# A change to a kernel

A Trainium2 kernel in Tile for eight cores. Each change is traced through the code before it is run; then its result is given, and at the end why.

## The inputs

From the reference program:

~~~python
D_MODEL = 1024
BATCH = 1
SEQ = 512
DEPTH = 2
CHUNK = 64
EPS = 1e-6
A_HEADS = 4
A_WIDTH = D_MODEL
A_HEAD_DIM = A_WIDTH // A_HEADS
CONV_WIDTH = 4
B_HEADS = 8
B_WIDTH = D_MODEL
B_HEAD_DIM = B_WIDTH // B_HEADS
SB_BLOCK = 128
POOL_WINDOWS = (2, 4, 8, 16)
C_GROUPS = len(POOL_WINDOWS)
C_WIDTH = 2 * D_MODEL
C_GROUP_DIM = C_WIDTH // C_GROUPS
N_EVEN = (DEPTH + 1) // 2
N_ODD = DEPTH // 2
EVEN_SPLITS = [A_WIDTH] * 5 + [A_HEADS] * 2 + [B_WIDTH] * 4
EVEN_IN = sum(EVEN_SPLITS)
EVEN_OUT = A_WIDTH + B_WIDTH
ODD_IN = 2 * C_WIDTH
kernel_name = "hybrid_mlstm_stickbreak_pool_trunk"
_drawn_inputs = setup_float32
def setup_float32(seed: int = 0) -> dict:
    key = jax.random.key(0)
    ks = jax.random.split(key, 14)
    f32 = jnp.float32
    x = jax.random.normal(ks[0], (BATCH, SEQ, D_MODEL), f32)
    pre_norm_g = 1.0 + 0.02 * jax.random.normal(ks[1], (DEPTH, D_MODEL), f32)
    post_norm_g = 1.0 + 0.02 * jax.random.normal(ks[2], (DEPTH, D_MODEL), f32)
    w_in_ab = jax.random.normal(ks[3], (N_EVEN, D_MODEL, EVEN_IN), f32) * D_MODEL ** -0.5
    conv_qk = jax.random.normal(ks[4], (N_EVEN, CONV_WIDTH, 2 * A_WIDTH), f32) * CONV_WIDTH ** -0.5
    bias_i = 0.1 * jax.random.normal(ks[5], (N_EVEN, A_HEADS), f32)
    bias_f = 3.0 + 3.0 * jax.random.uniform(ks[6], (N_EVEN, A_HEADS), f32)
    head_norm_g = 1.0 + 0.02 * jax.random.normal(ks[7], (N_EVEN, A_WIDTH), f32)
    w_out_ab = jax.random.normal(ks[8], (N_EVEN, EVEN_OUT, D_MODEL), f32) * EVEN_OUT ** -0.5
    w_in_c = jax.random.normal(ks[9], (N_ODD, D_MODEL, ODD_IN), f32) * D_MODEL ** -0.5
    pool_w = jax.random.normal(ks[10], (N_ODD, C_GROUPS, C_GROUP_DIM, C_GROUP_DIM), f32) * C_GROUP_DIM ** -0.5
    pool_scale = 1.0 + 0.1 * jax.random.normal(ks[11], (N_ODD, C_WIDTH), f32)
    w_out_c = jax.random.normal(ks[12], (N_ODD, C_WIDTH, D_MODEL), f32) * C_WIDTH ** -0.5
    return {"x": x, "pre_norm_g": pre_norm_g, "post_norm_g": post_norm_g,
            "w_in_ab": w_in_ab, "conv_qk": conv_qk, "bias_i": bias_i, "bias_f": bias_f,
            "head_norm_g": head_norm_g, "w_out_ab": w_out_ab,
            "w_in_c": w_in_c, "pool_w": pool_w, "pool_scale": pool_scale, "w_out_c": w_out_c}
def setup_float32(seed=0):
    import zlib
    import numpy as np
    out = dict(_drawn_inputs(seed))
    spreads = {}
    factors = {'post_norm_g': 2.75, 'bias_i': 8.0, 'head_norm_g': 4.288}
    for name, (base, spread) in spreads.items():
        noise = np.random.default_rng([zlib.crc32(name.encode()), seed]).standard_normal(out[name].shape)
        drawn = base * np.exp(spread * noise) if base else spread * noise
        out[name] = __import__('jax').numpy.asarray(drawn.astype(out[name].dtype))
    for name, factor in factors.items():
        out[name] = (out[name] * factor).astype(out[name].dtype)
    return out
def setup_inputs():
    return {k: jnp.asarray(v).astype(jnp.bfloat16) for k, v in setup_float32(0).items()}
~~~

## The kernel

This version passes the check below. Parts that the changes do not touch are left out, as marked.

~~~python
import numpy as np
import ml_dtypes
import concourse.bass as bass
from concourse import mybir
F32 = mybir.dt.float32
BF16 = mybir.dt.bfloat16
AF = mybir.ActivationFunctionType
OP = mybir.AluOpType
ET = mybir.EngineType
GROUPS = [list(range(8))]
EPS = 1e-6
def input_shard_spec():
    return {}
def _tables():
    p = np.arange(128)
    ident = (p[:, None] == p[None, :]).astype(np.float32)
# ... lines 17 to 20 left out
    pair = ((p[:, None] % 32) == (p[None, :] % 32)).astype(np.float32)
    cb = np.concatenate([ident, negstrict, negones], 1)
    cf = np.concatenate([ident, tri, ones, pair], 1)
# ... lines 24 to 39 left out
def kernel(tc, ins, outs):
    nc = tc.nc
    out = outs[0]
    x = ins["x"]
# ... lines 44 to 49 left out
    with (
        tc.sbuf_pool(name="const", bufs=1) as cp,
        tc.sbuf_pool(name="wts", bufs=1) as wp,
        tc.psum_pool(name="ps", bufs=8) as pp,
        tc.manual_schedule(engines={ET.PE, ET.Activation, ET.DVE, ET.Pool, ET.SP}),
    ):
        def psum(dtype=F32, name="ps"):
            n = 512 if dtype == F32 else 1024
            return pp.tile([128, n], dtype, tag="ps", name=name)
        cb = cp.tile([128, 3 * 128], BF16, name="cb")
        cf = cp.tile([128, 4 * 128], F32, name="cf")
        ident = cb[:, 0:128]
# ... lines 62 to 64 left out
        trif = cf[:, 128:256]
        onesf = cf[:, 256:384]
        pairf = cf[:, 384:512]
        poolT = cp.tile([128, 3, 2, 128], BF16, name="poolT")
        rows_g = cp.tile([8, 128], BF16, name="rows_g")
        rows_c = cp.tile([16, 128], BF16, name="rows_c")
        rows_p = cp.tile([2, 128], BF16, name="rows_p")
        colg = cp.tile([128, 8], F32, name="colg")
        colc = cp.tile([128, 16], F32, name="colc")
        epst = cp.tile([128, 1], F32, name="epst")
        xown = cp.tile([128, 2, 256], BF16, name="xown")
        gvec = cp.tile([128, 3, 256], BF16, name="gvec")
        gate_b = cp.tile([128, 2], BF16, name="gate_b")
        hng = cp.tile([128, 256], BF16, name="hng")
        gT = cp.tile([128, 8, 2, 64], BF16, name="gT")
        h1T = cp.tile([128, 2, 8, 32], BF16, name="h1T")
        g2T = [cp.tile([128, 8, 64], BF16, name="g2T%d" % i) for i in range(2)]
        x2 = cp.tile([128, 2, 256], BF16, name="x2")
        rec1 = cp.tile([128, 8, 2, 64], BF16, name="rec1")
        rec2 = [cp.tile([128, 8, 256], BF16, name="rec2%d" % i) for i in range(2)]
        rec3 = [cp.tile([128, 8, 64], BF16, name="rec3%d" % i) for i in range(2)]
        rec4 = [cp.tile([128, 8, 256], BF16, name="rec4%d" % i) for i in range(2)]
        w_out0 = wp.tile([128, 16, 1024], BF16, name="w_out0")
        w_out1 = wp.tile([128, 16, 1024], BF16, name="w_out1")
        wpc = wp.tile([128, 8, 512], BF16, name="wpc")
        wzc = wp.tile([128, 8, 256], BF16, name="wzc")
        poolw = wp.tile([128, 4, 256], BF16, name="poolw")
        w_in_r = ins["w_in_ab"][0, :, :].rearrange("(j p) c -> p j c", p=128)
# ... lines 93 to 106 stand in the diff
            for _ in range(n):
                nc.tensor.matmul(ps[:], lhsT=idle[:, 0:128], rhs=idle[:], start=True, stop=True)
        nc.vector.memset(idle[:], 0.0)
        keep_clock(5)
        nc.vector.memset(epst[:], EPS)
        nc.scalar.dma_start(out=rows_g[:], in_=ins["pre_norm_g"][0, :].rearrange("(j p) -> j p", p=128))
        nc.sync.dma_start(out=ident, in_=cb_d[:, 0:128])
        load_x(0)
        load_x(1)
        seg0 = p4 * 256 + (pid // 4) * 5128
        nc.sync.dma_start(out=Wv[:, :, 256:264], in_=w_in_r[:, :, 5120:5128])
        nc.sync.dma_start(out=Wv[:, :, 0:256], in_=w_in_r[:, :, bass.ds(seg0 + 2048, 256)])
        load_x(2)
        load_x(3)
# ... lines 121 to 138 stand in the diff
            nc.sync.dma_start(out=poolw[:], in_=ins["pool_w"][0, bass.ds(pid // 2, 1), :, bass.ds((pid % 2) * 256, 256)].rearrange("o (j p) c -> p (o j) c", p=128))
            nc.sync.dma_start(out=rows_p[:], in_=ins["pool_scale"][0, bass.ds(pid * 256, 256)].rearrange("(j p) -> j p", p=128))
            for k in range(0, 16, 4):
                load_w(w_out0, ins["w_out_ab"], k, k + 4)
            for q in range(4):
                sl = slice(32 * q, 32 * q + 32)
                cs = slice(256 * q, 256 * q + 256)
                nc.sync.dma_start(out=xown[sl, :, :], in_=x[0, bass.ds(pid * 64, 64), cs].rearrange("(i t) c -> t i c", i=2))
# ... lines 147 to 153 stand in the diff
                self.tp = [None] * 4
                self.r = sp.tile([128, 4], F32, name="r")
                self.rb = sp.tile([128, 2, 4, 128], BF16, tag="rb", bufs=1, name="rb")
                self.rh = sp.tile([128, 2, 4], BF16, name="rh2")
                self.rbc = sp.tile([128, 512], F32, name="rbc")
            def cols(self):
                rp = psum(BF16)
                nc.tensor.transpose(rp[:, 0:8], rows_g[:], ident[0:8, 0:8])
                nc.vector.tensor_copy(colg[:], rp[:, 0:8])
# ... lines 163 to 174 stand in the diff
                    nc.tensor.transpose(tp[:, j * 128:(j + 1) * 128], xt[:, b, j * 128:(j + 1) * 128], ident)
                self.tp[b] = tp
            def evac(self, b):
                nc.vector.tensor_tensor(
                    hT[:, :, b * 128:(b + 1) * 128], self.tp[b][:].rearrange("p (j t) -> p j t", j=8),
                    colg[:].unsqueeze(2).broadcast_to([128, 8, 128]), OP.mult)
            def row_sb(self):
                nc.vector.tensor_copy(self.rh[:, 0, :], self.r[:])
                nc.vector.tensor_tensor(self.rh[:, 1, :], self.r[:], self.rh[:, 0, :], OP.subtract)
                nc.vector.tensor_copy(self.rb[:, 0, :, :], self.rh[:, 0, :].unsqueeze(2).broadcast_to([128, 4, 128]))
                nc.vector.tensor_copy(self.rb[:, 1, :, :], self.rh[:, 1, :].unsqueeze(2).broadcast_to([128, 4, 128]))
            def row(self):
                ps = psum()
                for b in range(4):
                    for e in range(2):
                        nc.tensor.matmul(ps[:, b * 128:(b + 1) * 128], lhsT=self.rb[:, e, b, :], rhs=ident,
                                         start=(e == 0), stop=(e == 1))
                nc.scalar.copy(self.rbc[:], ps[:])
            def run(self, vproj):
                self.cols()
                keep_clock(2)
                q = [None] * 4
                for b in range(2):
                    self.trans(b)
                    q[b] = self.square(b)
                    self.evac(b)
                    self.recip(b, q[b])
                keep_clock(4)
                q[2] = self.square(2)
                q[3] = self.square(3)
# ... lines 205 to 216 left out
        def proj_fm(seg, cblk):
            ps = psum()
# ... lines 219 to 221 left out
        def branch_a(sp):
            nc.sync.dma_start(out=W[:, :, 4, :], in_=w_in_r[:, :, bass.ds(p4 * 256 + 4096, 256)])
            nc.gpsimd.dma_start(
                out=rows_c[:],
                in_=ins["conv_qk"][0, :, :].rearrange("k (w r) -> (k w) r", w=2)[:, bass.ds(p4 * 256, 256)].rearrange("m (j p) -> m j p", p=128))
            nc.gpsimd.dma_start(out=gate_b[:, 0:1], in_=ins["bias_i"][0, bass.ds(p4, 1)].partition_broadcast(128))
            nc.gpsimd.dma_start(out=gate_b[:, 1:2], in_=ins["bias_f"][0, bass.ds(p4, 1)].partition_broadcast(128))
            nc.gpsimd.dma_start(out=hng[:], in_=ins["head_norm_g"][0, bass.ds(p4 * 256, 256)].partition_broadcast(128))
            nc.gpsimd.dma_start(out=cf[:], in_=cf_d[:, :])
            load_late()
            V = sp.tile([128, 4, 256], BF16, tag="Va", name="V")
# ... lines 233 to 238 left out
            def vproj(b):
                ps = psum()
                for j in range(8):
                    nc.tensor.matmul(ps[:, 0:264], lhsT=hT[:, j, b * 128:(b + 1) * 128], rhs=Wv[:, j, :], start=(j == 0), stop=(j == 7))
                nc.vector.tensor_scalar(gt[:, b, :], ps[:, 256:264], st.r[:, b:b + 1], None, OP.mult)
                nc.scalar.activation(V[:, b, :], ps[:, 0:256], AF.Copy, scale=st.r[:, b:b + 1])
            st.run(vproj)
            rhalf = sp.tile([128, 4], F32, name="rhalf")
            nc.vector.tensor_scalar(rhalf[:], st.r[:], 0.5, None, OP.mult)
            rp = psum(BF16)
            nc.tensor.transpose(rp[:, 0:16], rows_c[:], ident[0:16, 0:16])
            nc.vector.tensor_copy(colc[:], rp[:, 0:16])
            def sm(name, n=4):
                return sp.tile([128, n], F32, tag=name, name=name)
            ig = sm("ig"); fx = sm("fx"); spf = sm("spf"); spx = sm("spx")
            cC = sm("cC"); aa = sm("aa"); Mp = sm("Mp"); fl = sm("fl"); flr = sm("flr")
            bias32 = sm("bias32", 2)
            nc.vector.tensor_copy(bias32[:], gate_b[:])
            nc.vector.tensor_scalar(fx[:], gt[:, :, bass.ds(p4 + 4, 1)].rearrange("p b o -> p (b o)"), bias32[:, 1:2], None, OP.add)
            nc.vector.tensor_scalar(ig[:], gt[:, :, bass.ds(p4, 1)].rearrange("p b o -> p (b o)"), bias32[:, 0:1], None, OP.add)
            nc.scalar.activation(spf[:], fx[:], AF.Softplus, scale=-1.0)
            nc.vector.memset(spx[:, 0:1], 0.0)
            for b in range(1, 4):
                nc.vector.tensor_tensor(spx[:, b:b + 1], spx[:, b - 1:b], spf[:, b - 1:b], OP.add)
# ... lines 263 to 267 left out
            def conv_mm(w, c, after=None):
# ... lines 269 to 271 left out
                u = sp.tile([128, 512], F32, tag="u", bufs=2, name="u")
                nc.vector.tensor_tensor(u[:], ps[:], st.rbc[:], OP.mult)
                a = sp.tile([128, 512], F32, tag="acc", bufs=4, name="acc")
                nc.scalar.activation(a[:], u[:], AF.Copy, scale=tap(w, c, 3))
                t0 = None
                if (w, c) != (0, 1):
                    t0 = sp.tile([128, 512], F32, tag="t0", bufs=2, name="t0")
                    nc.gpsimd.tensor_scalar(t0[:], u[:], tap(w, c, 0), None, OP.mult)
                acc[w, c] = (a, u, t0)
            def conv_taps(w, c):
                a, ps, t0 = acc[w, c]
                for k in ((2, 1) if t0 else (2, 1, 0)):
                    sh = 3 - k
                    nc.vector.scalar_tensor_tensor(a[:, sh:], ps[:, 0:512 - sh], tap(w, c, k), a[:, sh:], OP.mult, OP.add)
                if t0:
                    nc.gpsimd.tensor_tensor(a[:, 3:], a[:, 3:], t0[:, 0:509], OP.add)
            def conv_act(w, c):
                nc.scalar.activation(qk[:, w * 2 + c, :], acc[w, c][0][:], AF.Silu)
            conv_mm(1, 0)
            conv_taps(1, 0)
            pc = psum()
            abw = sp.tile([128, 4, 128], F32, tag="rb", bufs=1, name="abw")
            conv_mm(1, 1, lambda: (
                nc.tensor.matmul(pc[:, 0:4], lhsT=trif, rhs=spf[:], start=True, stop=False),
                nc.tensor.matmul(pc[:, 0:4], lhsT=onesf, rhs=spx[:], start=False, stop=True),
                nc.vector.tensor_copy(cC[:], pc[:, 0:4]),
                nc.vector.tensor_tensor(aa[:], cC[:], ig[:], OP.add),
                nc.vector.tensor_copy(abw[:], aa[:].unsqueeze(2).broadcast_to([128, 4, 128]))))
            conv_taps(1, 1)
            conv_mm(0, 0)
            abc_ps = psum()
            for b in range(4):
                nc.tensor.matmul(abc_ps[:, b * 128:(b + 1) * 128], lhsT=abw[:, b, :], rhs=identf, start=True, stop=True)
            Mbc = sp.tile([128, 512], F32, tag="Mbc", name="Mbc")
            nc.vector.tensor_tensor_scan(Mbc[:], abc_ps[:], zero1[:].broadcast_to([128, 512]), 0.0, OP.max, OP.max)
            Wt = []
            for s in range(4):
                n = 512 - 128 * s
                wt = sp.tile([128, n], F32, tag="Wt%d" % s, name="wt")
                nc.scalar.activation(wt[:], Mbc[:, s * 128:], AF.Exp, bias=aa[:, s:s + 1], scale=-1.0)
                Wt.append(wt)
            conv_taps(0, 0)
            conv_mm(0, 1)
            so = sp.tile([128, 4, 256], BF16, tag="so", name="so")
            zg = sp.tile([128, 4, 256], BF16, tag="zg", name="zg")
            def oz_mm(b):
                ps = psum()
                for j in range(8):
                    nc.tensor.matmul(ps[:], lhsT=hT[:, j, b * 128:(b + 1) * 128], rhs=W[:, j, 3:5, :], start=(j == 0), stop=(j == 7))
                return ps
            def oz_act(b, ps):
# ... lines 323 to 330 stand in the diff
                nc.vector.scalar_tensor_tensor(jk[:], Mbc[:, b * 128:(b + 1) * 128], 1.0, identf, OP.mult, OP.mult, accum_out=Mp[:, b:b + 1])
            nc.vector.tensor_tensor(flr[:], cC[:], Mp[:], OP.subtract)
            nc.scalar.activation(fl[:], flr[:], AF.Exp)
            conv_taps(0, 1)
            for wt in Wt:
                nc.gpsimd.affine_select(out=wt[:, 0:128], in_=wt[:, 0:128], pattern=[[1, 128]], compare_op=OP.is_ge, fill=0.0, base=0, channel_multiplier=-1)
            conv_act(1, 0)
            conv_act(1, 1)
# ... lines 339 to 353 stand in the diff
                ps = psum()
                for c in range(2):
                    nc.tensor.matmul(ps[:, 0:n], lhsT=qk[:, 2 + c, s * 128:(s + 1) * 128], rhs=qk[:, c, s * 128:], start=(c == 0), stop=(c == 1))
# ... lines 357 to 404 stand in the diff
                    nc.vector.tensor_copy(dst, src)
                else:
                    nc.scalar.copy(dst, src)
        def branch_b(sp):
            nc.gpsimd.dma_start(out=cf[:], in_=cf_d[:, :])
            load_late()
            V = sp.tile([128, 4, 256], BF16, tag="Va", name="Vb")
            qk = sp.tile([128, 4, 512], BF16, tag="qk", name="qkb")
            sz = sp.tile([128, 2, 512], BF16, tag="sz", name="sz")
            S32 = [[None] * 4, [None] * 4]
            ZP = [[None] * 4, [None] * 4]
            SBm = [[None] * 4, [None] * 4]
            AA = [[None] * 4, [None] * 4]
            ZN = []
            st = Start(sp)
            def vproj(b):
                ps = psum()
                for j in range(8):
                    nc.tensor.matmul(ps[:, 0:256], lhsT=hT[:, j, b * 128:(b + 1) * 128], rhs=Wv[:, j, 0:256], start=(j == 0), stop=(j == 7))
                nc.scalar.activation(V[:, b, :], ps[:, 0:256], AF.Copy, scale=st.r[:, b:b + 1])
            def q_proj(h):
                ps = proj_fm(0, h)
                nc.vector.scalar_tensor_tensor(qk[:, h, :], ps[:], 128.0 ** -0.5, st.rbc[:], OP.mult, OP.mult)
            def k_proj(h):
                ps = proj_fm(1, h)
                nc.vector.tensor_tensor(qk[:, 2 + h, :], ps[:], st.rbc[:], OP.mult)
            def scores(h):
                for k in range(4):
                    n = 512 - 128 * k
                    ps = psum()
                    nc.tensor.matmul(ps[:, 0:n], lhsT=qk[:, 2 + h, k * 128:(k + 1) * 128], rhs=qk[:, h, k * 128:], start=True, stop=False, skip_group_check=True)
                    ZP[h][k] = ps
            def softplus(h):
                for k in (3, 2, 1, 0):
                    n = 512 - 128 * k
                    s32 = sp.tile([128, n], F32, tag="s32%d" % k, bufs=2, name="s32")
                    nc.scalar.activation(s32[:], ZP[h][k][:, 0:n], AF.Softplus)
                    S32[h][k] = s32
                    sb = sp.tile([128, n], BF16, tag="sb%d" % k, bufs=2, name="sb")
# ... lines 444 to 458 left out
            def expo(h):
                for k in (3, 2, 1, 0):
                    n = 512 - 128 * k
                    a = sp.tile([128, n], BF16, tag="A%d" % k, bufs=2, name="a")
# ... lines 463 to 465 left out
            def attend(h):
                po = psum()
                for k in range(4):
                    nc.tensor.matmul(po[:, k * 128:512], lhsT=V[:, k, h * 128:(h + 1) * 128], rhs=AA[h][k][:], start=(k == 0), stop=(k == 3), skip_group_check=True)
                nc.vector.scalar_tensor_tensor(
                    gT[:, :, h, :], po[:].rearrange("p (s t) -> p s t", s=8), 0.5, sz[:, h, :].rearrange("p (s t) -> p s t", s=8), OP.mult, OP.mult)
            def zproj(h):
                ps = proj_fm(3, h)
                zn = sp.tile([128, 512], F32, tag="zn", bufs=2, name="zn")
                nc.vector.tensor_tensor(zn[:], ps[:], st.rbc[:], OP.mult)
                ZN.append(zn)
            def zact(h):
                th = sp.tile([128, 512], F32, tag="th", bufs=2, name="th")
                nc.scalar.activation(th[:], ZN[h][:], AF.Tanh, scale=0.5)
                nc.vector.scalar_tensor_tensor(sz[:, h, :], th[:], 1.0, ZN[h][:], OP.add, OP.mult)
            st.run(vproj)
            q_proj(0)
            k_proj(0)
            q_proj(1)
            scores(0)
            softplus(0)
            k_proj(1)
            cums(0)
            sub(0)
            scores(1)
            softplus(1)
            zproj(0)
            expo(0)
            cums(1)
            sub(1)
            zact(0)
            zproj(1)
            expo(1)
# ... lines 499 to 504 stand in the diff
        with cmp.Else():
            with tc.tile_pool(name="arm_a", bufs=1) as sp:
                branch_a(sp)
        arm.__exit__(None, None, None)
        with tc.tile_pool(name="tail", bufs=1) as sp:
            def alltoall(dst, src, i):
                inc = cc.remote_dma_broadcast_einops(
                    dst[:].rearrange("p r c t -> p r (c t)"), src[:].rearrange("p s c t -> p s (c t)"),
                    remote_sem=cc.sems[i], rearrange="R p S f -> S p R f")
                cc.wait_inc(cc.sems[i], inc, acquire=[dst[:]])
            def allgather(dst, src, i):
                inc = cc.remote_dma_broadcast_einops(dst[:], src, remote_sem=cc.sems[i], repeat="R p f -> S p R f")
                cc.wait_inc(cc.sems[i], inc, acquire=[dst[:]])
# ... lines 518 to 553 stand in the diff
                    for c in range(4):
                        nc.tensor.matmul(ps[:, 256 * e:256 * e + 256], lhsT=wpT[:, c, (j + e) * 128:(j + e + 1) * 128], rhs=poolw[:, c, :],
                                         start=(c == 0), stop=(c == 3))
                return ps
            def fold_ev(j, ps, vec):
                src = ps[:].rearrange("p (e c) -> p e c", e=2)
                if vec:
# ... lines 561 to 578 stand in the diff
            nc.vector.tensor_copy(psc[:], rp[:, 0:2])
# ... lines 580 to 629 stand in the diff
                    h1T[:, i, :, :].rearrange("p (q f) t -> p f q t", f=2),
# ... lines 631 to 677 stand in the diff
            def zproj(i, c, ps, o):
                for j in range(8):
                    nc.tensor.matmul(ps[:, o:o + 256], lhsT=wzc[:, j, c * 128:(c + 1) * 128], rhs=hall[i][:, :, j, :],
                                     start=(j == 0), stop=(j == 7), skip_group_check=True)
            def mproj(i):
                ps = psum()
                for b in range(2):
                    for j in range(8):
                        for q in range(4):
                            nc.tensor.matmul(ps[32 * q:32 * q + 32, 256 * b:256 * b + 256], lhsT=hall[i][:, 4 * b + q, j, :], rhs=wf[:, j, :],
                                             start=(j == 0), stop=(j == 7), tile_position=(0, 32 * q), skip_group_check=True)
                return ps
            def pool(ps, c, i, o):
                for b in range(2):
                    m = msb[:, i, b, c * 128:(c + 1) * 128]
                    if i == 0:
                        nc.tensor.matmul(ps[:, 256 * c + 128 * b:256 * c + 128 * b + 128], lhsT=m, rhs=poolT[:, b, o, :],
                                         start=(b == 0 and c == 0), stop=False, skip_group_check=True)
                    else:
                        n = 96 if o == 0 and b == 1 else 128
                        off = 256 * c + 128 * b + (32 if o == 0 else 0)
                        nc.tensor.matmul(ps[:, off:off + n], lhsT=m, rhs=poolT[:, 2, 1 - o, 0:n],
                                         start=False, stop=True, skip_group_check=True)
            def gated(i):
                for c in range(2):
                    nc.vector.scalar_tensor_tensor(
                        g2T[i][:, :, 32 * c:32 * c + 32], pps[i][:, 256 * c:256 * c + 256].rearrange("p (r t) -> p r t", r=8),
                        psc[:, c:c + 1], szs[:, i, c, :].rearrange("p (r t) -> p r t", r=8), OP.mult, OP.mult)
                alltoall2(rec3[i], g2T[i], 3 + i)
            z0 = psum()
            for c in range(2):
                zproj(0, c, z0, 256 * c)
            nc.scalar.activation(szs[:, 0, :, :], z0[:].rearrange("p (c t) -> p c t", c=2), AF.Silu)
            m0 = mproj(0)
            nc.vector.tensor_copy(msb[:, 0, :, :], m0[:].rearrange("p (b c) -> p b c", b=2))
            m1 = mproj(1)
            for b in range(2):
                nc.scalar.copy(msb[:, 1, b, :], m1[:, 256 * b:256 * b + 256])
            pps = [psum() for _ in range(2)]
            for o in range(2):
                for c in range(2):
                    pool(pps[o], c, 0, o)
            z1 = [psum() for _ in range(2)]
            for o in range(2):
                for c in range(2):
                    pool(pps[o], c, 1, o)
            gated(0)
            zproj(1, 0, z1[0], 0)
            zproj(1, 1, z1[1], 0)
# ... lines 727 to 741 stand in the diff
                    nc.sync.dma_start(
# ... lines 743 to 758 stand in the diff
~~~

## The check

Each version is built for the chip and then run in the instruction-level simulator with its race detector on. The run must end, and the outputs must be finite and agree with the reference within bounds. A version can fail by a data race, a semaphore race, a deadlock, NaN or inf, wrong values, a read of memory that it has not written, or a refusal by the build. The simulator fills memory that was never written with NaN and refuses most reads of bytes that still belong to an earlier tile. Tile gives a tile its slot at its first write; tiles of one tag take their slots in the order in which the code first writes them, while other ready work may be reordered; a deadlock over slots is found when the kernel is built.

## Change 1, to the kernel above

~~~diff
--- before.py
+++ after.py
@@ -93,14 +93,14 @@
         arm = tc.tile_pool(name="arm", bufs=1)
         sp = arm.__enter__()
         hT = sp.tile([128, 8, 512], BF16, name="hT")
-        xt = sp.tile([128, 4, 1024], BF16, name="xt")
+        xt = wp.tile([128, 4, 1024], BF16, name="xt")
         W = sp.tile([128, 8, 5, 256], BF16, name="W")
         Wv = sp.tile([128, 8, 264], BF16, name="Wv")
         def load_x(b):
             nc.sync.dma_start(out=xt[:, b, :], in_=x[0, b * 128:(b + 1) * 128, :])
-        def warm_sqrt(pool):
+        def warm(pool, func):
             t = pool.tile([128, 1], F32, tag="warm", bufs=1, name="warm")
-            nc.scalar.activation(t[:], epst[:], AF.Sqrt)
+            nc.scalar.activation(t[:], epst[:], func)
         idle = cp.tile([128, 512], BF16, name="idle")
         def keep_clock(n):
             ps = psum()
@@ -121,18 +121,27 @@
         for seg in (1, 0, 3):
             nc.sync.dma_start(out=W[:, :, seg, :], in_=w_in_r[:, :, bass.ds(seg0 + seg * 1024, 256)])
         nc.gpsimd.dma_start(out=cb[:, 128:384], in_=cb_d[:, 128:384])
-        warm_sqrt(cp)
+        warm(cp, AF.Softplus)
         cctx = tc.collective(
             replica_groups=GROUPS, sems=7,
             shared_outs=[rec1[:], rec2[0][:], rec2[1][:], rec3[0][:], rec3[1][:], rec4[0][:], rec4[1][:]])
         cc = cctx.__enter__()
-        def rstd(sp, ss, n, name, m=1):
-            q = sp.tile([128, m], F32, tag="q" + name, bufs=4, name="q")
-            nc.scalar.activation(q[:], ss, AF.Sqrt, bias=epst[:], scale=1.0 / n)
-            r = sp.tile([128, m], F32, tag="r" + name, bufs=4, name="r")
-            return q, r
+        def inv_sqrt(dst, src, add):
+            nc.gpsimd.tensor_scalar(dst, src, add, -0.5, OP.add, OP.pow)
         def load_w(dst, src, k0, k1):
             nc.sync.dma_start(out=dst[:, k0:k1, :], in_=src[0, k0 * 128:k1 * 128, :].rearrange("(k p) c -> p k c", p=128))
+        def fold_t(j):
+            tp = psum(BF16)
+            for e in range(2):
+                for c in range(4):
+                    o = (e * 4 + c) * 128
+                    nc.tensor.transpose(tp[:, o:o + 128], wpc[:, j + e, c * 128:(c + 1) * 128], ident)
+            dstv = wpT[:, :, j * 128:(j + 2) * 128].rearrange("p c (e d) -> p e c d", e=2)
+            srcv = tp[:].rearrange("p (e c d) -> p e c d", e=2, c=4)
+            if j % 4:
+                nc.vector.tensor_copy(dstv, srcv)
+            else:
+                nc.scalar.copy(dstv, srcv)
         def load_late():
             nc.gpsimd.dma_start(out=poolT[:], in_=pool_d[bass.ds(pid // 2, 1), :, :].rearrange("o p f -> p (o f)"))
             nc.sync.dma_start(out=wpc[:], in_=ins["w_in_c"][0, :, bass.ds((pid // 2) * 512, 512)].rearrange("(j p) c -> p j c", p=128))
@@ -147,7 +156,6 @@
                 nc.sync.dma_start(out=gvec[sl, 0:2, :], in_=ins["post_norm_g"][:, cs].partition_broadcast(32))
                 nc.sync.dma_start(out=gvec[sl, 2, :], in_=ins["pre_norm_g"][1, cs].partition_broadcast(32))
             nc.sync.dma_start(out=wzc[:], in_=ins["w_in_c"][0, :, bass.ds(pid * 256 + 2048, 256)].rearrange("(j p) c -> p j c", p=128))
-            load_w(w_out1, ins["w_out_c"], 0, 3)
         class Start:
             def __init__(self, sp):
                 self.sp = sp
@@ -163,12 +171,10 @@
             def square(self, b):
                 junk = self.sp.tile([128, 1024], BF16, tag="junk", bufs=1, name="junk")
                 ss = self.sp.tile([128, 1], F32, tag="ss", bufs=4, name="ss")
-                nc.scalar.activation(junk[:], xt[:, b, :], AF.Square, accum_out=ss[:])
-                q = self.sp.tile([128, 1], F32, tag="qx", bufs=4, name="q")
-                nc.scalar.activation(q[:], ss[:], AF.Sqrt, bias=epst[:], scale=1.0 / 1024)
-                return q
+                nc.scalar.activation(junk[:], xt[:, b, :], AF.Square, scale=1.0 / 32, accum_out=ss[:])
+                return ss
             def recip(self, b, q):
-                nc.vector.reciprocal(self.r[:, b:b + 1], q[:])
+                inv_sqrt(self.r[:, b:b + 1], q[:], EPS)
             def trans(self, b):
                 tp = psum(BF16)
                 for j in range(8):
@@ -323,8 +329,6 @@
                 nc.scalar.activation(so[:, b, :], ps[:, 0:256], AF.Tanh, scale=rhalf[:, b:b + 1])
                 nc.scalar.activation(zg[:, b, :], ps[:, 256:512], AF.Silu, scale=st.r[:, b:b + 1])
                 nc.gpsimd.tensor_tensor(zg[:, b, :], zg[:, b, :], hng[:], OP.mult)
-            def so_fix(b):
-                nc.vector.tensor_scalar(so[:, b, :], so[:, b, :], 0.5, 0.5, OP.mult, OP.add)
             ozp = [oz_mm(0)]
             for b in range(4):
                 jk = sp.tile([128, 128], F32, tag="jk", bufs=1, name="jk")
@@ -339,15 +343,12 @@
             conv_act(0, 0)
             conv_act(0, 1)
             oz_act(0, ozp[0])
-            so_fix(0)
             ozp.append(oz_mm(1))
             oz_act(1, ozp[1])
-            so_fix(1)
             ozp.append(oz_mm(2))
             oz_act(2, ozp[2])
             ozp.append(oz_mm(3))
             oz_act(3, ozp[3])
-            warm_sqrt(sp)
             P = []
             for s in range(4):
                 n = 512 - 128 * s
@@ -357,48 +358,43 @@
                 pt = sp.tile([128, n], BF16, tag="P%d" % s, name="pt")
                 nc.vector.scalar_tensor_tensor(pt[:], ps[:, 0:n], 0.0625, Wt[s][:], OP.mult, OP.mult)
                 P.append(pt)
-            so_fix(2)
-            so_fix(3)
-            keep_clock(3)
+            keep_clock(2)
+            nps = []
+            def num(b):
+                ps = psum()
+                for s in range(b + 1):
+                    nc.tensor.matmul(ps[:, 0:256], lhsT=P[s][:, (b - s) * 128:(b - s + 1) * 128], rhs=V[:, s, :], start=(s == 0), stop=(s == b))
+                nps.append(ps)
+            for b in range(3):
+                num(b)
             pd = psum()
             for b in range(4):
                 for s in range(b + 1):
                     nc.tensor.matmul(pd[:, b:b + 1], lhsT=P[s][:, (b - s) * 128:(b - s + 1) * 128], rhs=ones1[:], start=(s == 0), stop=(s == b))
-            dm = sm("dm"); dn = sm("dn"); rd = sm("rd")
-            nc.vector.scalar_tensor_tensor(dm[:], pd[:, 0:4], -1.0, fl[:], OP.mult, OP.max)
-            nc.vector.tensor_tensor(dn[:], pd[:, 0:4], dm[:], OP.max)
-            nc.vector.reciprocal(rd[:], dn[:])
-            nps = []
-            for b in range(4):
-                ps = psum()
-                for s in range(b + 1):
-                    nc.tensor.matmul(ps[:, 0:256], lhsT=P[s][:, (b - s) * 128:(b - s + 1) * 128], rhs=V[:, s, :], start=(s == 0), stop=(s == b))
-                nps.append(ps)
-            keep_clock(6)
-            ss2 = sm("ss2")
-            qh = sm("qh")
-            rh = sm("rh")
+            num(3)
+            keep_clock(2)
+            fold_t(0)
+            dm = sm("dm"); dn = sm("dn"); e4 = sm("e4"); ss2 = sm("ss2"); rh = sm("rh")
             hz = []
             for b in range(4):
                 ha = sp.tile([128, 256], F32, tag="ha", bufs=4, name="ha")
-                nc.vector.scalar_tensor_tensor(ha[:], nps[b][:, 0:256], rd[:, b:b + 1], so[:, b, :], OP.mult, OP.mult)
+                nc.vector.scalar_tensor_tensor(ha[:], so[:, b, :], 1.0, nps[b][:, 0:256], OP.add, OP.mult)
                 hj = sp.tile([128, 256], F32, tag="hj", bufs=1, name="hj")
-                nc.scalar.activation(hj[:], ha[:], AF.Square, accum_out=ss2[:, b:b + 1])
+                nc.scalar.activation(hj[:], ha[:], AF.Square, scale=1.0 / 16, accum_out=ss2[:, b:b + 1])
                 z = sp.tile([128, 256], BF16, tag="hz", bufs=4, name="hz")
-                (nc.vector if b == 3 else nc.gpsimd).tensor_tensor(z[:], ha[:], zg[:, b, :], OP.mult)
+                (nc.vector if b >= 2 else nc.gpsimd).tensor_tensor(z[:], ha[:], zg[:, b, :], OP.mult)
                 hz.append(z)
-                if b % 2:
-                    nc.scalar.activation(qh[:, b - 1:b + 1], ss2[:, b - 1:b + 1], AF.Sqrt, bias=epst[:], scale=1.0 / 256)
+                if b == 1:
+                    nc.vector.scalar_tensor_tensor(dm[:], pd[:, 0:4], -1.0, fl[:], OP.mult, OP.max)
+                    nc.vector.tensor_tensor(dn[:], pd[:, 0:4], dm[:], OP.max)
+                    nc.vector.scalar_tensor_tensor(e4[:], dn[:], 4.0 * EPS, dn[:], OP.mult, OP.mult)
             for b in range(4):
-                if b % 2 == 0:
-                    nc.vector.reciprocal(rh[:, b:b + 2], qh[:, b:b + 2])
+                inv_sqrt(rh[:, b:b + 1], ss2[:, b:b + 1], e4[:, b:b + 1])
                 ya = sp.tile([128, 256], BF16, tag="ya", bufs=4, name="ya")
                 nc.vector.tensor_scalar(ya[:], hz[b][:], rh[:, b:b + 1], None, OP.mult)
                 tp = psum(BF16)
                 for c in range(2):
                     nc.tensor.transpose(tp[:, c * 128:(c + 1) * 128], ya[:, c * 128:(c + 1) * 128], ident)
-                if b % 2:
-                    keep_clock(2)
                 src = tp[:, 0:256].rearrange("p (c s t) -> p c s t", c=2, s=2)
                 dst = gT[:, 2 * b:2 * b + 2, :, :].rearrange("p s c t -> p c s t")
                 if b == 3:
@@ -499,6 +495,8 @@
             attend(0)
             zact(1)
             attend(1)
+            fold_t(0)
+        wpT = xt
         with tc.If(pid >= 4) as cmp:
             with tc.tile_pool(name="arm_b", bufs=1) as sp:
                 branch_b(sp)
@@ -518,36 +516,22 @@
             def alltoall2(dst, src, i):
                 inc = cc.remote_dma_broadcast_einops(dst[:], src[:], remote_sem=cc.sems[i], rearrange="R p S f -> S p R f")
                 cc.wait_inc(cc.sems[i], inc, acquire=[dst[:]])
-            def square(src, name):
+            def square(src, ss):
                 jk = sp.tile([128, 256], BF16, tag="rjk", bufs=2, name="rjk")
-                ss = sp.tile([128, 1], F32, name="ss_" + name)
-                nc.scalar.activation(jk[:], src, AF.Square, accum_out=ss[:])
-                return ss
-            def rnorm(ss, name):
+                nc.scalar.activation(jk[:], src, AF.Square, scale=1.0 / 32, accum_out=ss)
+            def pairs(src):
                 ps = psum()
-                nc.tensor.matmul(ps[:, 0:1], lhsT=pairf, rhs=ss[:], start=True, stop=True)
-                q, r = rstd(sp, ps[:, 0:1], 1024, name)
-                nc.vector.reciprocal(r[:], q[:])
-                return r
+                n = src.shape[1]
+                nc.tensor.matmul(ps[:, 0:n], lhsT=pairf, rhs=src, start=True, stop=True)
+                t = sp.tile([128, n], F32, tag="prs%d" % n, bufs=2, name="prs")
+                nc.vector.tensor_copy(t[:], ps[:, 0:n])
+                return t[:]
             def out_proj(ps, lhs, w, ks, first, last):
                 for k in ks:
                     for q in range(4):
                         nc.tensor.matmul(ps[32 * q:32 * q + 32, 0:256], lhsT=lhs(k), rhs=w[:, k, 256 * q:256 * q + 256],
                                          start=(k == first), stop=(k == last), tile_position=(0, 32 * q), skip_group_check=True)
-            wpT = sp.tile([128, 4, 1024], BF16, name="wpT")
             wf = sp.tile([128, 8, 256], BF16, name="wf")
-            def fold_t(j):
-                tp = psum(BF16)
-                for e in range(2):
-                    for c in range(4):
-                        o = (e * 4 + c) * 128
-                        nc.tensor.transpose(tp[:, o:o + 128], wpc[:, j + e, c * 128:(c + 1) * 128], ident)
-                dstv = wpT[:, :, j * 128:(j + 2) * 128].rearrange("p c (e d) -> p e c d", e=2)
-                srcv = tp[:].rearrange("p (e c d) -> p e c d", e=2, c=4)
-                if j % 4:
-                    nc.vector.tensor_copy(dstv, srcv)
-                else:
-                    nc.scalar.copy(dstv, srcv)
             def fold_mm(j, es=(0, 1), ps=None):
                 ps = ps or psum()
                 for e in es:
@@ -561,18 +545,19 @@
                     nc.vector.tensor_copy(wf[:, j:j + 2, :], src)
                 else:
                     nc.scalar.copy(wf[:, j:j + 2, :], src)
-            warm_sqrt(sp)
+            warm(sp, AF.Silu)
             alltoall(rec1, gT, 0)
             gate = sp.tile([1, 6], BF16, name="gate")
             nc.sync.dma_start(out=gate[:, 0:2], in_=rec1[0:1, 0, 0, 0:2])
-            for k in range(3, 9, 2):
+            for k in range(0, 6, 2):
                 load_w(w_out1, ins["w_out_c"], k, k + 2)
             Sx = sp.tile([128, 2], F32, name="Sx")
             for i in range(2):
                 jk = sp.tile([128, 256], BF16, tag="rjk", bufs=2, name="rjk")
-                nc.scalar.activation(jk[:], xown[:, i, :], AF.Square, accum_out=Sx[:, i:i + 1])
-            for j in range(0, 8, 2):
+                nc.scalar.activation(jk[:], xown[:, i, :], AF.Square, scale=1.0 / 32, accum_out=Sx[:, i:i + 1])
+            for j in range(2, 8, 2):
                 fold_t(j)
+            f0 = fold_mm(0)
             rp = psum(BF16)
             nc.tensor.transpose(rp[:, 0:2], rows_p[:], ident[0:2, 0:2])
             psc = sp.tile([128, 2], F32, name="psc")
@@ -580,50 +565,44 @@
             x1 = [sp.tile([128, 256], F32, name="x1%d" % i) for i in range(2)]
             lhs1 = [lambda k, i=i: rec1[:, k // 2, k % 2, 32 * i:32 * i + 32] for i in range(2)]
             y1 = [psum() for _ in range(2)]
-            S = [sp.tile([128, 2], F32, name="S%d" % i) for i in range(2)]
-            ra = [None] * 2
-            pX = psum()
-            nc.tensor.matmul(pX[:, 0:2], lhsT=pairf, rhs=Sx[:], start=True, stop=True)
+            S = [sp.tile([128, 3], F32, name="S%d" % i) for i in range(2)]
+            yg = [sp.tile([128, 256], F32, name="yg%d" % i) for i in range(2)]
+            hy = [sp.tile([128, 256], BF16, name="hy%d" % i) for i in range(2)]
+            hx = [sp.tile([128, 256], BF16, name="hx%d" % i) for i in range(2)]
+            for i in range(2):
+                nc.vector.tensor_tensor(hx[i][:], xown[:, i, :], gvec[:, 2, :], OP.mult)
             negx = sp.tile([128, 2], F32, name="negx")
             biasx = sp.tile([128, 2], F32, name="biasx")
-            nc.vector.tensor_scalar(negx[:], pX[:, 0:2], -1.0, None, OP.mult)
-            nc.vector.tensor_scalar(biasx[:], pX[:, 0:2], 1.0 / 1024, EPS, OP.mult, OP.add)
-            yg = [sp.tile([128, 256], F32, name="yg%d" % i) for i in range(2)]
-            h1 = [sp.tile([128, 256], BF16, name="h1%d" % i) for i in range(2)]
+            def xsums():
+                ps = pairs(Sx[:])
+                nc.vector.tensor_scalar(negx[:], ps, -1.0, None, OP.mult)
+                nc.vector.tensor_scalar(biasx[:], ps, EPS, None, OP.add)
             def sums(i):
+                square(y1[i][:, 0:256], S[i][:, 0:1])
                 nc.vector.tensor_tensor(yg[i][:], y1[i][:, 0:256], gvec[:, 0, :], OP.mult)
+                square(yg[i][:], S[i][:, 1:2])
                 jv = sp.tile([128, 256], F32, tag="jv", bufs=1, name="jv")
-                nc.vector.scalar_tensor_tensor(jv[:], yg[i][:], 2.0, xown[:, i, :], OP.mult, OP.mult, accum_out=S[i][:, 1:2])
-            def sums_act(i):
-                jk = sp.tile([128, 256], BF16, tag="rjk", bufs=2, name="rjk")
-                nc.scalar.activation(jk[:], yg[i][:], AF.Square, accum_out=S[i][:, 0:1])
-            def rn1(i, sa):
-                ps = psum()
-                nc.tensor.matmul(ps[:, 0:1], lhsT=pairf, rhs=sa[:], start=True, stop=True)
-                q, r = rstd(sp, ps[:, 0:1], 1024, "a%d" % i)
-                return q, r
+                nc.vector.scalar_tensor_tensor(jv[:], yg[i][:], 2.0 / 1024, xown[:, i, :], OP.mult, OP.mult, accum_out=S[i][:, 2:3])
+                nc.vector.tensor_tensor(hy[i][:], yg[i][:], gvec[:, 2, :], OP.mult)
+            def norms(i, ps):
+                t = sp.tile([128, 4], F32, name="t%d" % i)
+                r = t[:, 0:1]
+                inv_sqrt(r, ps[:, 0:1], EPS)
+                nc.gpsimd.tensor_scalar(t[:, 1:2], ps[:, 1:2], r, ps[:, 2:3], OP.mult, OP.add)
+                nc.gpsimd.tensor_scalar(t[:, 2:3], t[:, 1:2], r, negx[:, i:i + 1], OP.mult, OP.max)
+                inv_sqrt(t[:, 3:4], t[:, 2:3], biasx[:, i:i + 1])
+                dx = sp.tile([128, 128], BF16, tag="dx", bufs=2, name="dx")
+                dy = sp.tile([128, 128], BF16, tag="dy", bufs=2, name="dy")
+                nc.vector.tensor_scalar(dx[:], ident, t[:, 3:4], None, OP.mult)
+                nc.vector.tensor_scalar(dy[:], ident, t[:, 3:4], r, OP.mult, OP.mult)
+                return r, dx, dy
             def add1(i, r):
-                nc.vector.scalar_tensor_tensor(x1[i][:], yg[i][:], r[:], xown[:, i, :], OP.mult, OP.add)
-            def rn2(i, r):
-                ps = psum()
-                nc.tensor.matmul(ps[:, 0:2], lhsT=pairf, rhs=S[i][:], start=True, stop=True)
-                t = sp.tile([128, 2], F32, name="t%d" % i)
-                nc.vector.tensor_scalar(t[:, 0:1], ps[:, 0:1], r[:], ps[:, 1:2], OP.mult, OP.add)
-                nc.vector.tensor_scalar(t[:, 1:2], t[:, 0:1], r[:], negx[:, i:i + 1], OP.mult, OP.max)
-                q = sp.tile([128, 1], F32, name="qb%d" % i)
-                nc.scalar.activation(q[:], t[:, 1:2], AF.Sqrt, bias=biasx[:, i:i + 1], scale=1.0 / 1024)
-                r2 = sp.tile([128, 1], F32, name="rb%d" % i)
-                return q, r2
-            def gain(i):
-                nc.vector.tensor_tensor(h1[i][:], x1[i][:], gvec[:, 2, :], OP.mult)
-            def diag(i, r):
-                dg = sp.tile([128, 128], BF16, tag="dg", bufs=2, name="dg")
-                nc.vector.tensor_scalar(dg[:], ident, r[:], None, OP.mult)
-                return dg
-            def send1_mm(i, dg):
+                nc.vector.scalar_tensor_tensor(x1[i][:], yg[i][:], r, xown[:, i, :], OP.mult, OP.add)
+            def send1_mm(i, dx, dy):
                 tp = psum()
                 for f in range(2):
-                    nc.tensor.matmul(tp[:, f * 128:(f + 1) * 128], lhsT=h1[i][:, f * 128:(f + 1) * 128], rhs=dg[:], start=True, stop=True)
+                    nc.tensor.matmul(tp[:, f * 128:(f + 1) * 128], lhsT=hx[i][:, f * 128:(f + 1) * 128], rhs=dx[:], start=True, stop=False)
+                    nc.tensor.matmul(tp[:, f * 128:(f + 1) * 128], lhsT=hy[i][:, f * 128:(f + 1) * 128], rhs=dy[:], start=False, stop=True)
                 return tp
             def send1(i, tp):
                 nc.scalar.copy(
@@ -631,47 +610,35 @@
                     tp[:, 0:256].rearrange("p (f q t) -> p f q t", f=2, q=4))
                 allgather(rec2[i], h1T[:, i, :, :].rearrange("p j t -> p (j t)"), 1 + i)
             out_proj(y1[0], lhs1[0], w_out0, range(16), 0, 15)
-            sa0 = square(y1[0][:, 0:256], "a0")
-            out_proj(y1[1], lhs1[1], w_out0, range(6), 0, 15)
-            qa0, ra0 = rn1(0, sa0)
+            fold_ev(0, f0, False)
             sums(0)
-            sums_act(0)
-            nc.vector.reciprocal(ra0[:], qa0[:])
-            add1(0, ra0)
-            out_proj(y1[1], lhs1[1], w_out0, range(6, 11), 0, 15)
-            qb0, rb0 = rn2(0, ra0)
-            gain(0)
-            out_proj(y1[1], lhs1[1], w_out0, range(11, 16), 0, 15)
-            nc.vector.reciprocal(rb0[:], qb0[:])
-            dg0 = diag(0, rb0)
-            sa1 = square(y1[1][:, 0:256], "a1")
-            f0 = fold_mm(0, (0,))
-            tp0 = send1_mm(0, dg0)
+            out_proj(y1[1], lhs1[1], w_out0, range(10), 0, 15)
+            xsums()
+            ps0 = pairs(S[0][:])
+            out_proj(y1[1], lhs1[1], w_out0, range(10, 16), 0, 15)
+            r0, dx0, dy0 = norms(0, ps0)
+            f1 = fold_mm(2, (0,))
+            tp0 = send1_mm(0, dx0, dy0)
+            sums(1)
             send1(0, tp0)
             nc.sync.dma_start(out=gate[:, 2:4], in_=rec2[0][0:1, 0, 0:2])
-            load_w(w_out1, ins["w_out_c"], 9, 10)
-            sums(1)
-            qa1, ra1 = rn1(1, sa1)
-            sums_act(1)
-            fold_mm(0, (1,), f0)
-            nc.vector.reciprocal(ra1[:], qa1[:])
-            add1(1, ra1)
-            fold_ev(0, f0, False)
-            f1 = fold_mm(2)
-            qb1, rb1 = rn2(1, ra1)
-            gain(1)
-            nc.vector.reciprocal(rb1[:], qb1[:])
-            dg1 = diag(1, rb1)
+            load_w(w_out1, ins["w_out_c"], 6, 7)
+            fold_mm(2, (1,), f1)
+            f2 = fold_mm(4, (0,))
+            ps1 = pairs(S[1][:])
+            fold_mm(4, (1,), f2)
+            r1, dx1, dy1 = norms(1, ps1)
             fold_ev(2, f1, False)
-            f2 = fold_mm(4)
             f3 = fold_mm(6)
-            tp1 = send1_mm(1, dg1)
+            tp1 = send1_mm(1, dx1, dy1)
             send1(1, tp1)
             nc.sync.dma_start(out=gate[:, 4:6], in_=rec2[1][0:1, 0, 0:2])
-            for k in range(10, 16, 2):
-                load_w(w_out1, ins["w_out_c"], k, k + 2)
+            for k in range(7, 16, 3):
+                load_w(w_out1, ins["w_out_c"], k, k + 3)
             fold_ev(4, f2, True)
             fold_ev(6, f3, True)
+            add1(0, r0)
+            add1(1, r1)
             szs = sp.tile([128, 2, 2, 256], F32, name="szs")
             msb = sp.tile([128, 2, 2, 256], BF16, name="msb")
             hall = [rec2[i][:].rearrange("p r (j t) -> p r j t", j=8) for i in range(2)]
@@ -727,15 +694,19 @@
             for c in range(2):
                 nc.scalar.activation(szs[:, 1, c, :], z1[c][:, 0:256], AF.Silu)
             gated(1)
-            warm_sqrt(sp)
             y2 = [psum() for _ in range(2)]
             lhs2 = [lambda k, i=i: rec3[i][:, k // 2, 32 * (k % 2):32 * (k % 2) + 32] for i in range(2)]
-            def fin(i, r):
+            def fin(i):
+                ss = sp.tile([128, 1], F32, name="ss%d" % i)
+                square(y2[i][:, 0:256], ss[:])
                 y = sp.tile([128, 256], F32, tag="yf", bufs=2, name="yf")
                 nc.vector.tensor_tensor(y[:], y2[i][:, 0:256], gvec[:, 1, :], OP.mult)
-                return y
-            def send2(i, yg, r):
-                nc.vector.scalar_tensor_tensor(x2[:, i, :], yg[:], r[:], x1[i][:], OP.mult, OP.add)
+                return y, ss
+            def send2(i, y, ss):
+                ps = pairs(ss[:])
+                r = sp.tile([128, 1], F32, name="rf%d" % i)
+                inv_sqrt(r[:], ps, EPS)
+                nc.vector.scalar_tensor_tensor(x2[:, i, :], y[:], r[:], x1[i][:], OP.mult, OP.add)
                 allgather(rec4[i], x2[:, i, :], 5 + i)
             def store(i):
                 for q in range(4):
@@ -743,16 +714,12 @@
                         out=out[0, :, 256 * q:256 * q + 256].rearrange("(r i t) c -> i t r c", r=8, i=2)[i],
                         in_=rec4[i][32 * q:32 * q + 32, :, :])
             out_proj(y2[0], lhs2[0], w_out1, range(16), 0, 15)
-            sc0 = square(y2[0][:, 0:256], "c0")
-            yf0 = fin(0, None)
+            f = fin(0)
             out_proj(y2[1], lhs2[1], w_out1, range(6), 0, 15)
-            rc0 = rnorm(sc0, "c0")
-            send2(0, yf0, rc0)
+            send2(0, *f)
             out_proj(y2[1], lhs2[1], w_out1, range(6, 16), 0, 15)
-            sc1 = square(y2[1][:, 0:256], "c1")
-            yf1 = fin(1, None)
-            rc1 = rnorm(sc1, "c1")
-            send2(1, yf1, rc1)
+            f = fin(1)
+            send2(1, *f)
             store(0)
             store(1)
         cctx.__exit__(None, None, None)
~~~

### Trace

1. The diff, hunk by hunk.
 - `xt` moves from pool `arm` to pool `wts`; `warm_sqrt` becomes `warm(pool, func)`.
 - `rstd` goes. `inv_sqrt` (Pool, add then pow) arrives, and `fold_t` moves to the top level.
 - `load_late` loses rows 0 to 2 of `w_out1`.
 - `Start.square` returns a scaled `ss`; `recip` uses Pool.
 - `so_fix` goes. Branch A's tail is rewritten: `nps`, `pd`, new `e4`, division folded into the norm.
 - Both branches call `fold_t(0)`, and `wpT = xt`.
 - Tail: `square`, `pairs`, `sums`, `norms`, `send1_mm` with `dx`/`dy`, new `hx`/`hy`, `w_out1` ranges, `fin`/`send2`.

2. `xt` and `wpT` share bytes. Can a fold write land while `xt` is still being read? `load_x` fills it before the If. Inside each arm `trans(b)` (PE) and `square(b)` (ACT) read it through `st.run`, and only then does the arm reach `fold_t(0)`, whose `nc.scalar.copy(dstv, srcv)` writes columns 0:256 of all four rows. It is the same tile object, so the write-after-read edges are recorded. Tail folds j=2,4,6 write 256:1024 after the If. j=0 is written in both arms, so `fold_mm(0)` finds its bytes whichever arm ran. The name `wpT` is bound before the If calls either function.

3. Sources of `fold_t(0)`: `wpc` is filled by `load_late()` in each arm before `st.run`; `ident` is loaded at the start. The BF16 transposes use o = 0,128,...,896, 1024 two-byte elements, one 2 KiB bank.

4. Space. During an arm the 8 KiB of `xt` only changes pool. In the tail it stays, and the old 8 KiB `wpT` is gone. `hx`, `hy`, `dx`, `dy` add 1 KiB + 1 KiB + 1 KiB in place of `h1` and `dg`, about 1.5 KiB net. No sum is needed.

5. Are Pool operands legal? The Trainium skill's PSUM page states that GpSimd cannot touch PSUM. `recip` reads `ss` (SBUF); branch A reads `ss2` and `e4` (SBUF). `pairs` ends with `nc.vector.tensor_copy(t[:], ps[:, 0:n])` and returns `t[:]`, so `norms` and `send2` hand Pool SBUF operands. `negx` and `biasx` are SBUF too. The pointer scalars are all F32 [128,1]. Whether pow exists on Pool the Trainium skill does not say; nothing printed refuses it. Its base is a mean square plus a positive term, hence positive.

6. Branch A arithmetic. `so` holds tanh(x/2), so `(so + 1) * num` is 2·dn times the old value h. The square with scale 1/16 gives 4dn²·mean(h²); `e4` is dn·4EPS·dn. The inverse root is rsqrt(mean h² + EPS)/(2dn), which cancels the factor exactly. dn is at least `fl`, an exponential, so it is positive. `zg` multiplies after the square, as before.

7. Order inside branch A. Vector writes `dm`, `dn`, `e4` at b=1, after `ha` 0 and 1, and Pool's first `inv_sqrt` follows z(0), z(1) and needs `e4` and `ss2` column 0. Vector z(2), z(3) precede every `ya`. Does any engine wait on something behind itself? ACT does the fold copy, then squares; the fold copy needs only PE transposes; PE reaches the `ya` transposes last. No cycle.

8. PSUM slots there: three `nps`, `pd`, `nps[3]`, `keep_clock`, the fold tile make at most seven live. Those of the four `tp` that find no free slot need earlier tiles such as `nps` and the fold tile released, by Vector and ACT instructions that depend only on PE work already issued. In branch B `fold_t(0)` follows `attend(1)`, when the score tiles have had their last readers queued.

9. `w_out1` coverage: range(0,6,2) gives 0-2, 2-4, 4-6; then 6-7; then 7-10, 10-13, 13-16. All sixteen rows are written before `out_proj(y2[0])`.

10. Tail norm. Scale 1/32 makes each square sum a share of the mean over 1024; `pairf` adds the four partitions equal modulo 32. For i=0: t0 = r = (mean y² + EPS)^-0.5; t1 = mean(yg²)·r + 2·mean(yg·x); t2 = max(t1·r, -mean x²); t3 = (t2 + mean x² + EPS)^-0.5. That is the norm of r·yg + x. `S[i]` columns 0 and 1 come from ACT, column 2 from Vector; all three are written before `pairs(S[i][:])`.

11. `send1_mm`: per half f, `hx` by diag(t3) starts, `hy` by diag(t3·r) adds, giving (x + r·yg)·g·t3. The second half's `start=True` clears the bank's bits; does it lose half 0? That group has finished, and the PSUM page states that only bits are cleared, not data. It closes.

12. Tail slots in first-write order: fold 2, 4, 6, f0, rp, y1[0], y1[1], psx, ps0, f1, tp0, f2, ps1, f3, tp1. Even with a strict ring of eight, f2 (12th) waits for f0, released by `fold_ev(0)` early on ACT; f3 (14th) waits for y1[0], released by `sums(0)`; tp1 (15th) waits for y1[1], released by `sums(1)`, which stands before `send1(0)`. Next z0 waits psx, m1 waits f1, pps[1] waits f2, released by Vector `fold_ev(4)`. None of the releasers needs a later PE instruction.

13. Do two live tiles fall on one tag? `t0` and `t1` matter because `r0` is read by `add1(0, r0)` after `norms(1)`. Lists such as `x1` and `g2T` with distinct `name=` in pools of one buffer show that the name is the tag, so these are separate slots. `prs3`, `prs1`, `dx`, `dy` have two buffers and two uses each.

14. y1 is read by ACT `square` and Vector `tensor_tensor`, a same-bank pair on two engines; both are accesses to one tile, which Tile serializes. Collectives: Pool does `norms(1)` after the first allgather's send; every core has sent index 0 before that point, so even a blocking wait on Pool is satisfied.

15. Weighing. No fault was established. The riskiest new access is the fold copy into `xt` inside the arms, closed by the preceding tracked reads in `st.run`; the remaining uncertainty is the pow on Pool. The forecast is that the version passes.

Verdict before the run: it passes the check (chance of passing: 85 in 100).

### Result

The version was refused by the build.

~~~text
AssertionError: tensor_scalar on nc.gpsimd: op0=add and op1=pow must each be one of bypass, add, subtract, mult, max, min, is_equal, is_gt, is_ge, is_le, is_lt, the Pool engine's TENSOR_SCALAR op set (neuron-cc: NCC_IXCG966 "Instruction engine check failed (Pool)"; a bit-vector op pair is a Vector-engine-only form there, NCC_IBIR766). not_equal and the bit-vector ops run on nc.vector.tensor_scalar; divide, pow, mod and abs_max on neither engine's tensor_scalar
~~~

## Trying a fix

The build refuses `nc.gpsimd.tensor_scalar` with op0=add and op1=pow: the Pool set in the message lacks pow, and its last sentence puts pow on neither engine's `tensor_scalar`. The one printed line with that pair is the body of `inv_sqrt`, which change 1 added in place of the `AF.Sqrt` activations and `nc.vector.reciprocal`. `recip`, branch A's `rh`, both roots in `norms` and `send2` all reach it; moving it to Vector would not help, since pow is on neither engine's `tensor_scalar`. The other new Pool `tensor_scalar` calls, in `norms`, use mult, add and max, which are allowed. A repair must give (src + add)^-0.5 with a number or a [128,1] operand as `add`. Doing it inside `inv_sqrt` mends every caller and keeps the scaled squares, `e4` and the folded division.

~~~diff
--- before.py
+++ after.py
@@ -128,5 +128,6 @@
         cc = cctx.__enter__()
         def inv_sqrt(dst, src, add):
-            nc.gpsimd.tensor_scalar(dst, src, add, -0.5, OP.add, OP.pow)
+            nc.scalar.activation(dst, src, AF.Sqrt, bias=epst[:] if isinstance(add, float) else add, scale=1.0)
+            nc.vector.reciprocal(dst, dst)
         def load_w(dst, src, k0, k1):
             nc.sync.dma_start(out=dst[:, k0:k1, :], in_=src[0, k0 * 128:k1 * 128, :].rearrange("(k p) c -> p k c", p=128))
~~~

Sqrt with a bias followed by a Vector reciprocal gives the same value, and the original kernel used both instructions. `epst` holds EPS; `e4` and `biasx` are F32 columns fit to be a bias. No tile is added, and the in-place reciprocal depends only on the preceding root. ACT and Vector gain waits, all on instructions written earlier, so no cycle should form. The remaining risk is a second fault that the refusal hid, in slots or in the rewritten norms. Chance of passing: 85 in 100.

The patched version passed the check.

The run confirms that the build accepts the root without pow and that the outputs agree within bounds; the patched version was not run on a chip. The root and the reciprocal give the same value only up to rounding and the error of the Sqrt table. The patch cures the fault for the check. It gives up one part of the change, the roots on Pool: `AF.Sqrt` returns to ScalarE and `reciprocal` to Vector, and no `warm` call names Sqrt. Every caller goes through `inv_sqrt`, so no other place needs mending.

## Why change 1 failed

The deciding rule is the builder's and comes from the message: both ops of a Pool `tensor_scalar` must belong to that engine's op set for this form, and pow does not. Before the change the printed roots used `AF.Sqrt` on ScalarE and `nc.vector.reciprocal`, so no printed line asked a pow of any engine.

On a chip. The build refuses this version, so no program exists and nothing reaches a chip.

The trace in hindsight. Step 5 went wrong. It raised the question whether pow exists on Pool, answered "nothing printed refuses it" and went on to the sign of the base, so the absence of a refusal stood in for support. Step 15 named that same pow as the remaining uncertainty, yet ranked the copy into `xt` as the riskiest access. The printed code could not show the op set, but it showed that the form was new: the visible Pool `tensor_scalar` in the earlier kernel uses `OP.mult` only, and the printed roots there went through `AF.Sqrt` and `reciprocal`. An op with no precedent, on which all the rewritten norms rest, deserved far more weight than a forecast of 85 allowed.

The patched version keeps the shared `xt` bytes, the folded division and the rewritten tail, and it passes, so no fault in those parts showed in the check.

One smaller point: step 14 allows for a blocking wait on Pool, but a default `cc.wait_inc` executes nothing and holds no engine, so there is no such wait to satisfy.

To carry over. When a change gives an engine's `tensor_scalar` an ALU op that the passing code never used there, such as `OP.pow`, which the message allows on neither Pool's nor Vector's, treat the engine's op set for that form as an open risk of a build refusal, not as closed because nothing read so far refuses it.
